# A change to a kernel

A Trainium2 kernel in raw Bass. Each change is traced through the code before it is run; then its result is given, and at the end why.

## The inputs

From the reference program:

~~~python
D_MODEL = 2048
BATCH = 1
SEQ = 256
DEPTH = 2
HEAD_DIM = 128
MIX_WIDTH = 2048
Q_BLOCK = 128
ROPE_THETA = 10000.0
EPS = 1e-6
MASKED = -1e30
FORCED = 1e9
NSA_HEADS = 8
NSA_KV_GROUPS = 2
NSA_CMP_LEN = 32
NSA_CMP_STRIDE = 16
NSA_CMP_HIDDEN = 256
NSA_SEL_LEN = 64
NSA_SEL_TOPN = 16
NSA_WINDOW = 512
DIFF_HEADS = 4
DIFF_QK_DIM = 64
DIFF_V_DIM = 128
DSA_HEADS = 12
DSA_KV_HEADS = 4
IDX_HEADS = 16
IDX_DIM = 64
DSA_TOPK_MAX = 256
MEM_HEADS = 4
MEM_LEN = 256
EVEN_SPLITS = (
    NSA_HEADS * HEAD_DIM,
    6 * NSA_KV_GROUPS * HEAD_DIM,
    NSA_HEADS * 3,
    NSA_HEADS * HEAD_DIM,
    DIFF_HEADS * 2 * DIFF_QK_DIM,
    DIFF_HEADS * 2 * DIFF_QK_DIM,
    DIFF_HEADS * DIFF_V_DIM,
    DIFF_HEADS * DIFF_V_DIM,
    MEM_HEADS * HEAD_DIM,
    MEM_HEADS * HEAD_DIM,
)
EVEN_IN = sum(EVEN_SPLITS)
ODD_IN = sum(ODD_SPLITS)
DEPTH_2 = 1
POOL_WIDTH = 1024
POOL_WINDOWS = (2, 4, 8, 16)
POOL_GROUPS = len(POOL_WINDOWS)
POOL_GROUP = POOL_WIDTH // POOL_GROUPS
def setup_inputs(seed=0):
    out = dict(first_inputs(seed))
    for name, value in second_inputs(seed + 1).items():
        if name != "x":
            out[name + "_2"] = value
    return out
def setup_inputs(seed=0):
    import zlib
    import numpy as np
    out = dict(_drawn_inputs(seed))
    spreads = {}
    factors = {'norm_gain': 3.049,
     'mem_norm_gain': 8.0,
     'mem_qk_gain': 8.0,
     'nsa_qk_gain': 8.0,
     'diff_qk_gain': 5.539,
     'diff_lambda': 7.103,
     'diff_subln_gain': 6.381,
     'dsa_qk_gain': 8.0,
     'g_mix_2': 4.806,
     'g_cross_2': 8.0,
     'g_mem_2': 8.0,
     'g_ffn_2': 64.0,
     'g_final_2': 7.839}
    for name, (base, spread) in spreads.items():
        noise = np.random.default_rng([zlib.crc32(name.encode()), seed]).standard_normal(out[name].shape)
        drawn = base * np.exp(spread * noise) if base else spread * noise
        out[name] = __import__('jax').numpy.asarray(drawn.astype(out[name].dtype))
    for name, factor in factors.items():
        out[name] = (out[name] * factor).astype(out[name].dtype)
    return out
~~~

## The kernel

This version passes the check below. Parts that the changes do not touch are left out, as marked.

~~~python
import math
from contextlib import ExitStack
import concourse.bass as bass
from concourse import mybir
import numpy as np
F32 = mybir.dt.float32
F32R = mybir.dt.float32r
BF16 = mybir.dt.bfloat16
I32 = mybir.dt.int32
U32 = mybir.dt.uint32
ALU = mybir.AluOpType
ACT = mybir.ActivationFunctionType
AX = mybir.AxisListType.X
P = 128
D = 2048
S = 256
NT = S // P
# ... lines 18 to 22 left out
RAW = 4
RAW_AT = 4096 + 4 * (NT * D + KC * 2 * S)
# ... lines 25 to 33 left out
def tables():
    f = np.float32
    out = {}
    out["ident"] = np.eye(P, dtype=f)
# ... lines 38 to 51 left out
    inv2 = (f(500000.0) ** (-np.arange(0, 32, 2, dtype=f) / f(32))).astype(f)
    out["inv2"] = np.tile(inv2[None], (P, 1))
# ... lines 54 to 84 left out
def build_in(nc, A, out, ctx):
    def sb(name, shape, dt=F32):
        return ctx.enter_context(nc.sbuf_tensor(name, shape, dt))
    def sem(name):
        return ctx.enter_context(nc.semaphore(name))
    ps = ctx.enter_context(nc.psum_tensor("ps", [P, 8, 512], F32))
    sb("to_2048", [P, 480])
    x = sb("x", [P, NT, D])
    hT = sb("hT", [P, KC, 2, S], F32R)
    hT_hi, hT_lo = hT[:, :, 0], hT[:, :, 1]
    w_lo = sb("w_lo", [P, RAW, 2048], F32R)
    w_hi = sb("w_hi", [P, RAW, 2048], F32R)
    raw = nc.alloc_sbuf_tensor_at("raw", [P, RAW, 2048], F32, offset=RAW_AT)
# ... lines 98 to 102 left out
    ident = sb("ident", [P, P])
# ... lines 104 to 107 left out
    small = sb("small", [P, 256])
# ... lines 109 to 117 left out
    landed = [sem(f"landed{s}") for s in range(RAW)]
    hi_done = sem("hi_done")
    lo_done = sem("lo_done")
# ... lines 121 to 152 left out
    mem_in = sem("mem_in")
    mem_half = sem("mem_half")
# ... lines 155 to 171 left out
    row_in = [sem(f"row_in{b}") for b in range(3)]
    row_used = sem("row_used")
    x_away = sem("x_away")
    x_back = sem("x_back")
# ... lines 176 to 181 stand in the diff
    fin_r = sem("fin_r")
    x_in = sem("x_in")
    fin_in = sem("fin_in")
    fin_sum = sem("fin_sum")
# ... lines 186 to 216 left out
    class Gemm:
        def __init__(self, w, c0, c1, dst, step=COLS, order=(0, 1, 2, 3)):
# ... lines 219 to 223 left out
            self.adds = dst is None
# ... lines 225 to 231 left out
    class OutGemm:
        def __init__(self, w, parts, columns):
# ... lines 234 to 237 left out
            for j, c, _, _ in self.steps[0] + self.steps[1]:
# ... lines 239 to 243 left out
    Y = W(0, NT, D)
    M_PROJ = Y[:, :, 0:1024]
# ... lines 246 to 253 left out
    RAWT, WINDOWS = W(10240, 4, S), Y[:, :, 0:1024]
# ... lines 255 to 264 left out
    g_memkv = [None, None]
    g_m = [None, None]
    g_out = [None, None]
    g_memkv[0] = Gemm(part("mem_w_kv", 0), 0, 1024, ("split2", MKV, MV[0]))
    g_memkv[1] = Gemm(part("mem_w_kv", 1), 0, 1024, ("split2", MKV1, MV1))
# ... lines 270 to 322 left out
    class Turn:
        def __init__(self, blocks, split=False, dve_only=False):
            self.first, self.blocks, self.split = len(turn_counts) - 1, blocks, split
# ... lines 326 to 347 left out
        return Turn(blocks, split=True)
# ... lines 349 to 396 left out
    for t in range(NT):
        for h in range(4):
            bu.append(dict(tile=t, nk=t + 1, kind="diff", q=[BQT[:, 2 * h + i, t * P:(t + 1) * P] for i in range(2)],
                           k=[BKT[:, h], BKT[:, h]],
                           v=[(lambda c_, h=h: B_PROJ[:, c_, 1024 + h * DH:1024 + (h + 1) * DH])],
                           mask=causal, dst=Y[:, t, 1024 + h * DH:1024 + (h + 1) * DH], gate=None))
# ... lines 403 to 417 left out
    plan["y0a"] = row_turn(Y, None, (2, 3))
# ... lines 419 to 422 left out
    def nsa_units(kv, comp):
        return plain_units(8, lambda h: AQT[:, h], lambda h: AKT[:, 2 * kv + h // 4],
                           lambda h: (lambda c_: A_PROJ[:, c_, EA_KV + 768 + 512 * kv + (h // 4) * DH:
                                                        EA_KV + 768 + 512 * kv + (h // 4 + 1) * DH]),
                           lambda t, h: Y[:, t, h * DH:(h + 2) * DH], mask=causal, causal_keys=True, kind="gated",
# ... lines 428 to 432 left out
    plan["y0b"] = row_turn(Y, None, (0, 1))
# ... lines 434 to 440 left out
    plan["y1a"] = row_turn(Y, None, (3,))
# ... lines 442 to 446 left out
    plan["ac"] = Attention(plain_units(
        12, lambda h: CQT[:, h], lambda h: CKT[h // 3],
        lambda h: (lambda c_: C_PROJ[:, c_, 2048 + (h // 3) * DH:2048 + (h // 3 + 1) * DH]),
        lambda t, h: Y[:, t, h * DH:(h + 2) * DH], mask=mask2, causal_keys=True, kind="silued",
        gate=lambda t, h: [C_PROJ[:, t, 3664 + (h + i) * DH:3664 + (h + i + 1) * DH] for i in range(2)]))
    plan["y1b"] = row_turn(Y, None, (0, 1, 2))
# ... lines 453 to 456 left out
    plan["ad"] = Attention(plain_units(
        8, lambda h: DQT[:, h], lambda h: DKT[:, h],
        lambda h: (lambda c_: D_PROJ[:, c_, 3072 + h * DH:3072 + (h + 1) * DH]),
        lambda t, h: Y[:, t, h * DH:(h + 2) * DH], mask=mask2, causal_keys=True, kind="dilated"), aside=True)
    plan["y2"] = row_turn(Y, None, (2, 3), shift=8)
    plan["mem2"] = row_turn(Y, G_MEM2)
# ... lines 463 to 465 left out
    plan["ax"] = Attention(plain_units(
        4, lambda h: XQT[:, h], lambda h: XKT[:, h],
        lambda h: (lambda c_: XKV[:, c_, 512 + h * DH:512 + (h + 1) * DH]),
        lambda t, h: Y[:, t, h * DH:(h + 2) * DH]))
    plan["y3"] = row_turn(Y, None, (0,))
    plan["x4"] = row_turn(Y, G_FFN)
# ... lines 472 to 494 left out
    ROWS = [W(22912, D), W(18432, D), x[:, 1]]
    HROW, GROW = W(20864, D), W(22912, D)
    x_kept = nc.dram_tensor("x_kept", (P, D), F32, kind="Internal").ap()
# ... lines 498 to 533 left out
    LAM = W(11264, 4, 64)
    GFIN = W(16384, D)
    XG, XG1 = W(4096, 1024), W(8192, D)
    posi = sb("posi", [P, NT], I32)
    inv2 = sb("inv2", [P, 16])
# ... lines 539 to 553 stand in the diff
            sp.dma_start(dst, it.src).then_inc(landed[n % RAW], 16)
            if n == RAW - 1:
                for t in range(NT):
                    sp.dma_start(x[:, t], A["x"][0, t * P:(t + 1) * P]).then_inc(x_in, 16)
        uu = A["w_u_t"]
        vv = A["w_v_2"][0].rearrange("(r c) d -> c r d", c=E1)
        for n, (what, q) in enumerate(order):
            of = uu if what == "U" else vv
            for m in range(QTR):
                e = QTR * n + m
                sp.wait_ge(item_used, n_static + e - 4 if e >= 4 else n_static + e - 3)
                sp.dma_start(raw_e[:, e % 5], of[q * QTR + m]).then_inc(landed_e[e % 5], 16)
        for t in range(NT):
            sp.wait_ge(dve_out, t + 1)
            sp.dma_start(out[0, t * P:(t + 1) * P, 1024:2048], x[:, t, 1024:2048]).then_inc(out_done, 16)
# ... lines 569 to 579 left out
    class Steps:
# ... lines 581 to 589 left out
        def meet(self):
            self.arrive()
            self.wait_all()
        def arrive(self):
            self.phase += 1
            self.eng.drain().then_inc(over, 1)
        def wait_all(self):
            self.eng.wait_ge(over, 3 * self.phase)
        def begin(self, g):
            self.slot, self.base = -1, g if isinstance(g, int) else 4 * g.first
# ... lines 600 to 602 left out
        def meet_at(self, slot):
            self.arrive()
# ... lines 605 to 620 left out
        def side(self, program, n):
            if program is not None:
                self.slot = n - self.base
                next(program, None)
        def rest(self, program):
            self.slot = 10 ** 6
            for _ in program:
                pass
    @block.tensor
    def _(pe):
        st = Steps(pe, None)
        turns = {}
        def turn_pair(name):
            if name not in turns:
                turns[name] = [turn_steps(plan[name]), 0]
            steps, pair = turns[name]
            if name == "mem0":
                pe.wait_ge(mem_half, 32)
                if pair >= 2:
                    pe.wait_ge(mem_in, 32)
            if name == "x0":
                pe.wait_ge(x_in, 32)
            if name == "mem2":
                pe.wait_ge(mem_in, 64)
            if name == "y0a" and pair == 0:
                pe.wait_ge(o_used, plan["ab"].first + len(plan["ab"].units))
            if name == "y0a" and pair == 0:
                st.take()
            if name == "y0b":
                pe.wait_ge(gated, 2 + pair)
            if name == "y1b":
                pe.wait_ge(o_used, plan["ac"].first + 6 + 2 * pair + 2)
            if name in ("x1", "x2"):
                pe.wait_ge(evac_dve, g_out[name == "x2"].dve0 + 4 + pair + 1)
            if name == "x3":
                pe.wait_ge(evac_dve, g_out2.dve0 + 8)
            if name == "y2" and pair == 0:
                attended(plan["ad"])
            next(steps)
            turns[name][1] += 1
        def gemm(g, side=None, turned=None, turning=None):
            n_full = sum(w == g.step for w in g.widths)
            def group(i, q, width, turned=None, turning=None, order=(0, 1, 2, 3)):
                par = (g.first + q) % 2
# ... lines 665 to 673 stand in the diff
                            hi, lo = hT_hi[:, c, t * P:(t + 1) * P], hT_lo[:, c, t * P:(t + 1) * P]
                            wh = w_hi[:, j, k * width:(k + 1) * width]
                            wl = w_lo[:, j, k * width:(k + 1) * width]
                            pe.matmul(o, hi, wh, start=(j + k == 0), stop=False)
# ... lines 678 to 684 stand in the diff
                    if side is not None:
                        st.side(side, 4 * (g.first + i) + j)
            def emptied(i):
                if not isinstance(i, int) or g.dve0 + i - 1 > 0:
                    if not g.adds:
                        pe.wait_ge(evac_act, i + (g.act0 - 1))
                    pe.wait_ge(evac_dve, i + (g.dve0 - 1))
            pairs = n_full // 2 if n_full >= 4 and side is None and not turned and not turning else 0
# ... lines 693 to 707 left out
        def out_part(g, p, rows=None, ahead=0, turning=None, side=None, after=None):
            first, sum0, steps = g.part(p)
            for _ in range(ahead):
                turn_pair(rows)
# ... lines 712 to 714 left out
            for m, (j, c, begins, ends) in enumerate(steps):
# ... lines 716 to 721 left out
                if g is g_out2 and p == 0:
                    pe.wait_ge(mix_lo, 4 * j + 4)
                pe.wait_ge(lo_done, n + 1)
                for k in range(4):
                    for t in range(NT):
                        o = ps[:, 2 * ((g.first + n_sum) % 2) + t, :]
                        hi, lo = hT_hi[:, 4 * j + k, t * P:(t + 1) * P], hT_lo[:, 4 * j + k, t * P:(t + 1) * P]
                        wh, wl = w_hi[:, n % RAW, k * COLS:(k + 1) * COLS], w_lo[:, n % RAW, k * COLS:(k + 1) * COLS]
# ... lines 730 to 734 left out
                if ahead and m == 0 and len(g.parts[p]) > ahead:
                    turn_pair(rows)
                if turning and m in turning[1]:
                    turn_pair(turning[0])
                st.side(side, n)
        def turn(T):
            for _ in turn_steps(T):
                pass
        def turn_steps(T):
            for b, (srcs, outs) in enumerate(T.blocks):
# ... lines 745 to 751 left out
                for i, s in enumerate(srcs):
                    rows, w = s.shape[0], s.shape[-1]
                    mm = pe.transpose(ps[0:w, 4 + n % 4, i * P:i * P + rows], s, ident[0:rows, 0:rows])
# ... lines 755 to 757 left out
        def scores(n):
# ... lines 759 to 762 left out
            for i in range(2):
                o = ps[:, u["bank"], i * w:(i + 1) * w]
                if u["mask"] is not None:
# ... lines 766 to 773 left out
        def attend(T):
            for _ in attend_steps(T):
                pass
        def attend_steps(T, started=None):
# ... lines 778 to 784 left out
            for r in range(N + 1):
# ... lines 786 to 788 left out
                if r < N:
# ... lines 790 to 799 left out
                    for i in range(len(u["v"])):
                        for c in range(u["nk"]):
                            mm = pe.transpose(ps[:, pt, m * P:(m + 1) * P],
                                              PB[:, n % 2, i, c * P:(c + 1) * P], ident[:])
# ... lines 804 to 841 left out
        def qk_phases():
            for _ in range(3):
                st.meet()
        def cmp_gemm(side):
            for j in range(2):
                pe.wait_ge(evac_act, cmp_act0 - 1 + j)
                pe.wait_ge(evac_dve, cmp_dve0 - 1 + j)
                for q in range(4):
                    n = 4 * cmp_first + 4 * j + q
                    pe.wait_ge(lo_done, n + 1)
                    pe.wait_ge(blk_lo, 4 * j + q + 1)
                    for l in range(8):
                        o = ps[0:32, 2 * ((cmp_first + j) % 2), 0:CMP_HID]
                        hi, lo = c_hi[:, q % 2, l * 32:l * 32 + 32], c_lo[:, q % 2, l * 32:l * 32 + 32]
                        wh = w_hi[:, n % RAW, l * CMP_HID:(l + 1) * CMP_HID]
                        wl = w_lo[:, n % RAW, l * CMP_HID:(l + 1) * CMP_HID]
# ... lines 858 to 863 left out
        def first_side():
# ... lines 865 to 869 left out
            yield from turn_steps(plan["raw"])
# ... lines 871 to 905 left out
        def compressed(r):
            if r == 5:
                pe.wait_ge(comp_soft, 2)
                for t in range(NT):
                    mm = pe.transpose(ps[:, 1, t * P:(t + 1) * P], PC[:, t], ident[:])
# ... lines 911 to 961 left out
        def index_side():
# ... lines 963 to 970 left out
            for v in range(16):
                t, b = v // 8, v % 8
                if v >= 2:
                    pe.wait_ge(relu_done, v - 1)
                for i in range(2):
                    mm = pe.matmul(ps[:, 4 + v % 2, i * S:(i + 1) * S], IQT[:, b, t * P:(t + 1) * P], IKZ[:, i],
                                   start=(i == 0), stop=True, skip_group_check=True)
                mm.then_inc(rel_ready, 1)
# ... lines 979 to 986 stand in the diff
        st.begin(g_m[0])
        gemm(g_m[0], side, turned="x0")
        st.rest(side)
        side = first_side()
# ... lines 991 to 999 left out
        for r, _ in enumerate(attend_steps(plan["as"], compressed_scores)):
# ... lines 1001 to 1019 left out
        gemm(g_in2, side, turned="x2")
# ... lines 1021 to 1023 left out
        gemm(g_xk, turned="mem2")
# ... lines 1025 to 1027 left out
        gemm(g_xq, side, turned="x3")
        st.rest(side)
        st.meet()
        turn(plan["xq"])
        st.meet()
        attend(plan["ax"])
        st.meet()
        turn(plan["y3"])
        st.meet()
        for j in range(4):
            n = 4 * co_first + j
            pe.wait_ge(lo_done, n + 1)
            for t in range(NT):
# ... lines 1041 to 1043 left out
                for k in range(4):
                    hi, lo = hT_hi[:, k, t * P:(t + 1) * P], hT_lo[:, k, t * P:(t + 1) * P]
                    wh, wl = w_hi[:, n % RAW, k * 512:(k + 1) * 512], w_lo[:, n % RAW, k * 512:(k + 1) * 512]
# ... lines 1047 to 1050 left out
        def scaled_pair(q):
            pe.wait_ge(rows_act, q + 1)
            pe.wait_ge(rows_dve, q + 1)
            turn_pair("x4")
# ... lines 1055 to 1071 left out
        for g in range(4):
# ... lines 1073 to 1075 left out
            for j in range(4):
                n = 4 * (pq_first + g) + j
                pe.wait_ge(lo_done, n + 1)
                if g == 0:
                    pe.wait_ge(turn_dve, turn_counts[plan["x4"].first + 2 * j + 2][1])
                for k in range(4):
                    for c in range(4):
# ... lines 1083 to 1087 left out
                        pe.matmul(o, w_hi[:, n % RAW, a:a + P], hT_hi[:, kc], start=first, stop=False,
                                  skip_group_check=True)
                        pe.matmul(o, w_hi[:, n % RAW, a:a + P], hT_lo[:, kc], start=False, stop=False,
                                  skip_group_check=True)
                        mm = pe.matmul(o, w_lo[:, n % RAW, a:a + P], hT_hi[:, kc], start=False, stop=last,
# ... lines 1093 to 1101 left out
        st.meet()
        def activations(i, s, q):
            e = u_first[q] - n_static + 4 * i + s
            pe.wait_ge(lo_done, 4 * i + (u_first[q] + s + 1))
# ... lines 1106 to 1127 left out
        def outputs(i, s, q, first, last):
            e = v_first[q] - n_static + 4 * i + s
            pe.wait_ge(lo_done, 4 * i + (v_first[q] + s + 1))
# ... lines 1131 to 1192 left out
    def sm(a, n=1):
        return small[:, a:a + n]
# ... lines 1195 to 1204 left out
    J_sub = head_jobs(Y, 1024, 4, DH, 2, 0.8, False)
# ... lines 1206 to 1215 left out
    def _(act):
        st = Steps(act, act_step)
# ... lines 1218 to 1220 left out
        def load(dst, src):
            act.dma_start(dst, src).then_inc(late_in, 16)
            late[0] += 16
        def loaded():
            act.wait_ge(late_in, late[0])
        def split(q, s, size):
            e = 4 * q + s - n_static if isinstance(q, int) else -1
            if e >= 0:
                act.wait_ge(item_used, n_static + e - 2)
                act.wait_ge(landed_e[e % 5], 16 * (e // 5) + 16)
                act.activation(hi_e[:, e % 3], raw_e[:, e % 5], ACT.Copy).then_inc(hi_done, 1)
                return
            act.wait_ge(landed[s], 16 * q + 16)
            act.activation(w_hi[:, s, 0:size], raw[:, s, 0:size], ACT.Copy).then_inc(hi_done, 1)
        deferred = []
        def settle():
            if deferred:
                n = deferred.pop() + 2
                split(n // 4, n % 4, items[n].size if n < n_static else 2048)
        def ahead(n, last=False):
# ... lines 1241 to 1245 left out
            split(n // 4, n % 4, items[n].size if n < n_static else 2048)
        turns = {}
        def turn_pair(name):
            if name not in turns:
                turns[name] = turn_steps(plan[name])
            next(turns[name])
        def gemm(g, side=None, turned=None, turning=None, rows=None):
            def evac(i):
# ... lines 1254 to 1256 left out
                par, w = (g.first + i) % 2, g.widths[i]
                dst = g.dst[1 + i][:, 0, 0:w] if isinstance(g.dst, tuple) else g.dst[:, 0, i * g.step:i * g.step + w]
                act.wait_ge(norm_r, norms[0])
                act.activation(dst, ps[:, 2 * par, 0:w], ACT.Copy, scale=sm(NR)).then_inc(evac_act, 1)
# ... lines 1261 to 1267 stand in the diff
                    if j == 1 and i > 0:
                        evac(i - 1)
                    if i == len(g.widths) - 1 and j == 3:
                        evac(i)
                    if turning and i == len(g.widths) - 1 and j in turning[1]:
                        turn_pair(turning[0])
                    st.side(side, 4 * (g.first + i) + j)
        def out_part(g, p, rows=None, fore=0, turning=None, side=None):
            first, sum0, steps = g.part(p)
            for _ in range(fore):
                turn_pair(rows)
            if rows == "y2":
                for t in range(NT):
                    act.dma_start(Y[:, t], A["mem_2"][t * P:(t + 1) * P]).then_inc(mem_in, 16)
            for m in range(len(steps)):
                ahead(first + m, m == len(steps) - 1)
                if fore and m == 0 and len(g.parts[p]) > fore:
                    turn_pair(rows)
                if turning and m in turning[1]:
                    turn_pair(turning[0])
                st.side(side, first + m)
        def norm_part(rows, slot, short):
            for t in range(NT):
                if slot == (0 if short else 1 + t):
                    act.activation(Y[:, t], rows[:, t], ACT.Square, accum_out=sm(NSUM + t)).then_inc(norm_sum, 1)
# ... lines 1293 to 1296 left out
        def turn(T):
            for _ in turn_steps(T):
                pass
        def turn_steps(T):
            for b, (srcs, outs) in enumerate(T.blocks):
                n = T.first + b
                if T.split:
                    act.wait_ge(turn_ready, n + 1)
                    for hi, lo, (c0, c1), gain in outs:
                        act.activation(hi, ps[:, 4 + n % 4, c0:c1], ACT.Copy,
                                       scale=1.0 if gain is None else gain).then_inc(turn_act, 1)
                elif n % 2 == 0:
                    act.wait_ge(turn_ready, n + 1)
                    for dst, (r0, r1), (c0, c1), scale in outs:
# ... lines 1311 to 1313 left out
                        act.activation(dst, src, ACT.Copy, scale=scale or 1.0).then_inc(turn_act, 1)
                if b % 2 == 1:
                    yield
        def attend(T):
            for _ in attend_steps(T):
                pass
        def attend_steps(T):
            N = len(T.units)
            lag = 2 if T.aside and T.rework else 1
            for r in range(N + lag):
# ... lines 1324 to 1334 left out
                if r >= lag:
# ... lines 1336 to 1342 left out
                    act.activation(PTB[:, n % 2, 0:m], ps[:, pt, 0:m * P].rearrange("p (m q) -> p m q", m=m),
                                   ACT.Copy).then_inc(pt_ready, 1)
                yield
        def squares(jobs, sq=SQ):
            for j, (src, n, dh, *_, where) in enumerate(jobs):
# ... lines 1348 to 1357 left out
        def qk(jobs, tables=(), mid=None, end=None):
            for _ in squares(jobs):
                pass
            loaded()
            st.meet()
            for dst, src in tables:
                load(dst, src)
# ... lines 1365 to 1368 left out
            loaded()
            st.meet()
            if end:
                end()
            st.meet()
        def silu(ap):
            act.activation(ap, ap, ACT.Silu)
        def gain_rows(pairs):
            for slot, ap in pairs:
                load(gsm[:, slot, 0:ap.shape[-1]], ap.partition_broadcast(P))
        def keys_side():
# ... lines 1380 to 1385 stand in the diff
            act.activation(sm(SS, tot), sm(SS, tot), ACT.Sqrt)
            yield from st.pair_at(AT_MK_HEADS)
            yield from st.pair_at(AT_MK_TURN)
            yield from st.until(AT_MK_TURN + 1)
            yield from turn_steps(plan["mk0"])
# ... lines 1391 to 1394 left out
        def odd_loads():
            act.wait_ge(gated, 3)
            load(MK[1], mk_kept)
            yield
            load(MV[1], mv_kept)
            yield
            gain_rows([(3, A["mem_qk_gain"][1, 0])])
            yield
            gain_rows([(0, A["dsa_qk_gain"][0, 0])])
            yield
            gain_rows([(1, A["dsa_qk_gain"][0, 1])])
            yield
            load(ROPE64_IN, A["rope64"])
        def memory_side(l):
            loaded()
# ... lines 1410 to 1415 left out
            if l == 0:
                for kept, src in ((mk_kept, MK1), (mv_kept, MV1)):
                    act.dma_start(kept, src).then_inc(kv_out, 16)
                gain_rows([(0, A["diff_qk_gain"][0, 0]), (1, A["diff_qk_gain"][0, 1]), (2, A["nsa_qk_gain"][0, 2])])
                load(LAM.rearrange("p a b -> p (a b)"),
                     A["diff_lambda"][0].rearrange("a b -> (a b)").partition_broadcast(P))
                load(ROPE64, A["rope64"])
                load(ROPE_A, A["rope128"])
                load(PET, A["pe_t"])
                load(W2, A["cmp_w2"])
                load(ROPE_C, A["rope_cmp"])
                load(VIS, A["cmp_vis"])
            yield from st.pair_at(AT_MEM_HEADS)
            silu(M_PROJ[:, :, 512:1024])
            loaded()
            yield from st.pair_at(AT_MEM_TURN)
            if l == 0:
                gain_rows([(3, A["nsa_qk_gain"][0, 3])])
# ... lines 1434 to 1437 left out
        def block(m):
            if m >= 2:
                act.wait_ge(item_used, 4 * cmp_first + m - 1)
            act.activation(c_hi[:, m % 2], WINDOWS[:, m // 4, m % 4 * S:(m % 4 + 1) * S], ACT.Copy).then_inc(blk_hi, 1)
        def first_side():
# ... lines 1443 to 1445 left out
            yield from turn_steps(plan["raw"])
            loaded()
# ... lines 1448 to 1465 left out
            gain_rows([(2, A["diff_subln_gain"][0])])
# ... lines 1467 to 1470 left out
            gain_rows([(j, A["nsa_qk_gain"][0, j]) for j in range(2)])
# ... lines 1472 to 1495 left out
            loaded()
# ... lines 1497 to 1504 left out
            loaded()
# ... lines 1506 to 1537 left out
        def compressed(r):
# ... lines 1539 to 1541 left out
            if r == 6:
                act.wait_ge(comp_mm, 2)
                act.activation(PCT, ps[:, 1, 0:2 * P].rearrange("p (t k) -> p t k", t=NT), ACT.Copy
                               ).then_inc(comp_turned, 1)
        def pool_loads():
            load(WPOOL.rearrange("p (g c) e -> p g c e", g=4),
                 A["w_pool_2"][0].rearrange("g (c p) e -> p g c e", p=P))
            yield
            load(POOLM, A["pool"].rearrange("p s g t -> p (s g) t"))
            yield
            load(sm(176, 8), A["pool_scale_2"])
# ... lines 1553 to 1556 left out
            load(inv2[:], A["inv2"])
        def pool_side():
            yield from st.until(AT_ANGLES - 1)
            loaded()
# ... lines 1561 to 1566 left out
            for b in range(2):
                act.activation(MIXT[:, 2 * b:2 * b + 2], ps[:, 4 + b, :].rearrange("p (a t) -> p a t", a=2), ACT.Copy)
            load(COUNT, A["dil_count"])
            load(W(16896, NT, S), A["dil_mask"])
            yield from st.until(AT_DQ - 1)
            loaded()
# ... lines 1573 to 1580 left out
            for c in range(8):
                act.wait_ge(mix_ready, c // 2 + 1)
                act.activation(hT_hi[:, c], ps[:, 4 + c // 2, (c % 2) * S:(c % 2 + 1) * S], ACT.Copy,
# ... lines 1584 to 1586 left out
        def index_side():
            yield from memory_side(1)
            yield from st.until(AT_ROPE - 1)
            loaded()
# ... lines 1591 to 1612 left out
            load(ROPE_IN, A["rope128"])
# ... lines 1614 to 1616 left out
            loaded()
# ... lines 1618 to 1620 left out
            act.activation(sm(SS, tot), sm(SS, tot), ACT.Sqrt)
            yield from st.pair_at(AT_HEADS)
            yield from st.until(AT_C_SILU)
            act.wait_ge(evac_act, g_cz.act0 + 3)
            act.wait_ge(evac_dve, g_cz.dve0 + 3)
            for t in range(NT):
                silu(C_PROJ[:, t, 3664:5200])
# ... lines 1628 to 1643 stand in the diff
        side = keys_side()
        st.begin(g_m[0])
        gemm(g_m[0], side, turned="x0", rows=x)
        st.rest(side)
        side = first_side()
# ... lines 1649 to 1666 left out
        for r, _ in enumerate(attend_steps(plan["as"])):
# ... lines 1668 to 1684 left out
        gemm(g_in2, side, turned="x2", rows=x)
# ... lines 1686 to 1688 left out
        gemm(g_xk, turned="mem2", rows=Y)
# ... lines 1690 to 1692 left out
        gemm(g_xq, side, turned="x3", rows=x)
        st.rest(side)
        st.meet()
        turn(plan["xq"])
        st.meet()
        attend(plan["ax"])
        st.meet()
        turn(plan["y3"])
        st.meet()
        load(IOTA, A["iota"])
        load(GROW, A["ffn_row"].partition_broadcast(P))
        for j in range(2):
            load(SKN[:, j], A["sub_keys"][j])
        def squared(j):
            act.wait_ge(evac_dve, co_dve0 + j + 1)
            for t in range(NT):
                act.activation(Y[:, t, j * 512:(j + 1) * 512], x[:, t, j * 512:(j + 1) * 512], ACT.Square,
# ... lines 1710 to 1716 left out
        loaded()
# ... lines 1718 to 1721 left out
        def scale_rows(q):
            act.activation(Y[:, 0, q * 512:(q + 1) * 512], x[:, 0, q * 512:(q + 1) * 512], ACT.Copy, scale=sm(NR)
                           ).then_inc(rows_act, 1)
        for q in range(4):
            scale_rows(q)
            if q in (1, 2):
                turn_pair("x4")
        settle()
        turn_pair("x4")
        def pq_evac(g):
            act.wait_ge(item_used, 4 * (pq_first + g) + 4)
            act.activation(PQT[:, 4 * g:4 * g + 2], ps[:, 2 * (g % 2), :].rearrange("p (a t) -> p a t", a=2),
                           ACT.Copy).then_inc(evac_act, 1)
        def take_scores(g):
            act.wait_ge(key_ready, 2 * g + 1)
            act.activation(SC[:, 0, 4 * g:4 * g + 4], ps[:, 4 + 2 * g % 4, :].rearrange("p (a t) -> p a t", a=4),
                           ACT.Copy).then_inc(key_act, 1)
        for g in range(4):
            for j in range(4):
                ahead(4 * (pq_first + g) + j, g == 3 and j == 3)
                if g + j == 0:
                    turn_pair("x4")
# ... lines 1744 to 1752 left out
        st.meet()
# ... lines 1754 to 1757 left out
        def u_split(i, s, q):
            split(i + (u_first[q] // 4 + (s + 2) // 4), (s + 2) % 4, 2048)
        def keep(i, s):
            act.wait_ge(gate_used, 4 * i + (s + 3))
            act.wait_ge(gates_out[s % 2], 32 * i + 16 * (s // 2 + 1))
            act.activation(STAGE[:, s % 2].rearrange("p (e t) -> p e t", t=TG),
                           ps[:, 2 + 2 * (s % 2):4 + 2 * (s % 2), :].rearrange("p a (t e) -> p e (a t)", t=TG // 2)[:, QTR:E1],
                           ACT.Copy).then_inc(kept, 1)
# ... lines 1766 to 1773 left out
        def high(i, s, q):
            if not isinstance(i, int) or 4 * i + s >= 4 or q > LASTU:
                act.wait_ge(item_used, 4 * i + (v_first[q] + s - 3))
            if q > LASTU and isinstance(i, int) and i + s == 0:
                act.wait_ge(weighed, PIECES + 2 * QTR)
            if q == 0 and isinstance(i, int) and i + s == 0:
                act.wait_ge(gate_used, 2 + STEPS)
            act.activation(C[s][:, 0:SD], CTS[q % 2][:, bass.ds(4 * i + s, 1)].rearrange("p a t -> p (a t)"),
                           ACT.Copy).then_inc(c_hi_done, 1)
        def u_part(q):
# ... lines 1784 to 1796 left out
            for s in range(RAW):
                if q == 0 and s == RAW - 2:
# ... lines 1799 to 1801 left out
                    act.activation(IOTA_B, IOTA.unsqueeze(2).broadcast_to([P, P, 2]), ACT.Copy).then_inc(paired, 1)
# ... lines 1803 to 1813 left out
        for pair, keys in ((E1B, E1T), (E2B, E2T)):
            act.activation(pair, keys[:, 0:SD].rearrange("p (u j) -> p u j", j=2), ACT.Copy).then_inc(paired, 1)
# ... lines 1816 to 1821 left out
        for q in range(PARTS):
            def v_step(i, s, last=False):
# ... lines 1824 to 1827 left out
                if not (last and s >= 2 and q == PARTS - 1):
                    split(i + (v_first[q] // 4 + (s + 2) // 4), (s + 2) % 4, 2048)
# ... lines 1830 to 1864 left out
        def left(t, src):
            act.wait_ge(fin_r, t + 1)
            act.activation(x[:, t, 0:1024], src, ACT.Copy, scale=sm(136 + t)).then_inc(act_out, 1)
# ... lines 1868 to 1889 left out
    def _(pool):
# ... lines 1891 to 1922 left out
    def _(dve):
        st = Steps(dve, dve_step)
# ... lines 1925 to 1928 left out
        def split(q, s, size):
            dve.wait_ge(hi_done, 4 * q + (s + 1))
            e = 4 * q + s - n_static if isinstance(q, int) else -1
            if e >= 0:
                dve.tensor_tensor(lo_e[:, e % 5], raw_e[:, e % 5], hi_e[:, e % 3].bitcast(F32),
                                  ALU.subtract).then_inc(lo_done, 1)
                return
            dve.tensor_tensor(w_lo[:, s, 0:size], raw[:, s, 0:size], w_hi[:, s, 0:size].bitcast(F32),
                              ALU.subtract).then_inc(lo_done, 1)
        deferred = []
        def settle():
            if deferred:
                n = deferred.pop() + 2
                split(n // 4, n % 4, items[n].size if n < n_static else 2048)
        def ahead(n, last=False):
# ... lines 1944 to 1948 left out
            split(n // 4, n % 4, items[n].size if n < n_static else 2048)
        turns = {}
        def turn_pair(name):
            if name not in turns:
                turns[name] = turn_steps(plan[name])
            next(turns[name])
        def gemm(g, side=None, turned=None, turning=None, normed=False):
            def evac(i):
# ... lines 1957 to 1961 left out
                        e = dve.tensor_tensor(xs, xs, ps[:, 2 * par + t, 0:w], ALU.add)
                else:
                    dst = g.dst[1 + i][:, 1, 0:w] if isinstance(g.dst, tuple) else g.dst[:, 1, i * g.step:i * g.step + w]
                    e = dve.tensor_scalar(dst, ps[:, 2 * par + 1, 0:w], sm(NR + 1), None, ALU.mult)
                e.then_inc(evac_dve, 1)
# ... lines 1967 to 1973 stand in the diff
                    if j == 1 and i > 0:
                        evac(i - 1)
                    if i == len(g.widths) - 1 and j == 3:
                        evac(i)
                    if turning and i == len(g.widths) - 1 and j in turning[1]:
                        turn_pair(turning[0])
                    st.side(side, 4 * (g.first + i) + j)
        def out_part(g, p, rows=None, fore=0, turning=None, side=None):
# ... lines 1982 to 1989 left out
            for _ in range(fore):
                turn_pair(rows)
            for m in range(len(steps)):
# ... lines 1993 to 1998 left out
                if fore and m == 0 and len(g.parts[p]) > fore:
                    turn_pair(rows)
                if turning and m in turning[1]:
                    turn_pair(turning[0])
                st.side(side, first + m)
        def norm_part(slot, short):
            if slot == (1 if short else 3):
                norms[0] += 1
                dve.wait_ge(norm_sum, 2 * norms[0])
                dve.tensor_scalar(sm(NSUM, 2), sm(NSUM, 2), 1.0 / D, EPS, ALU.mult, ALU.add).then_inc(norm_var, 1)
# ... lines 2009 to 2012 left out
        def turn(T):
            for _ in turn_steps(T):
                pass
        def turn_steps(T):
            for b, (srcs, outs) in enumerate(T.blocks):
                n = T.first + b
                if T.split:
                    for m, (hi, lo, (c0, c1), gain) in enumerate(outs):
                        dve.wait_ge(turn_act, turn_counts[n + 1][0])
                        src = ps[:, 4 + n % 4, c0:c1]
                        if gain is None:
                            dve.tensor_tensor(lo, src, hi.bitcast(F32), ALU.subtract).then_inc(turn_dve, 1)
                        else:
                            dve.scalar_tensor_tensor(out=lo, in0=src, scalar=gain, in1=hi.bitcast(F32),
                                                     op0=ALU.mult, op1=ALU.subtract).then_inc(turn_dve, 1)
# ... lines 2028 to 2039 left out
        def attend(T):
            for _ in attend_steps(T):
# ... lines 2042 to 2101 left out
        def rotate(*args):
            for _ in rotate_steps(*args):
                pass
        def rotate_steps(src, dst, n, dh, C, Sn, r=None, rows=P, ta=TA, tb=TB_):
            half = dh // 2
            if r is not None:
# ... lines 2108 to 2112 left out
            nc_ = hv(W(ta, n * dh)[0:rows], n) if r is None else dst
# ... lines 2114 to 2230 left out
        def block(m):
            dve.wait_ge(blk_hi, m + 1)
            dve.tensor_tensor(c_lo[:, m % 2], WINDOWS[:, m // 4, m % 4 * S:(m % 4 + 1) * S], c_hi[:, m % 2].bitcast(F32),
                              ALU.subtract).then_inc(blk_lo, 1)
# ... lines 2235 to 2238 left out
            yield from turn_steps(plan["raw"])
# ... lines 2240 to 2310 left out
        def compressed(r):
# ... lines 2312 to 2332 left out
            if r in (9, 10, 12, 13):
# ... lines 2334 to 2336 left out
                for h in range(4 * g, 4 * g + 4):
                    y = Y[:, t, h * P:(h + 1) * P]
# ... lines 2339 to 2345 left out
            if r in (15, 17, 18):
                t, cols = ((0, (0, 1024)), None, (1, (0, 512)), (1, (512, 1024)))[r - 15]
                dve.wait_ge(o_used, plan["as"].first + r - 2)
                y = Y[:, t, cols[0]:cols[1]]
                dve.tensor_tensor(y, y, A_PROJ[:, t, EA_Z + cols[0]:EA_Z + cols[1]], ALU.mult).then_inc(gated, 1)
        def rotate_part(c0):
            for t in range(NT):
# ... lines 2353 to 2361 left out
                dve.tensor_tensor(x1, r[0], r[1], ALU.subtract)
                done(dve.tensor_tensor(x2, r[2], r[3], ALU.add))
        def pool_side():
# ... lines 2365 to 2369 left out
            for t in range(NT):
                e = dve.tensor_scalar(ang[:, t], inv2[:], sm(184 + t), None, ALU.mult)
# ... lines 2372 to 2410 left out
            for c in range(8):
                dve.wait_ge(mix_hi, c - c % 2 + 2)
                dve.scalar_tensor_tensor(out=hT_lo[:, c], in0=ps[:, 4 + c // 2, (c % 2) * S:(c % 2 + 1) * S],
                                         scalar=sm(176 + c), in1=hT_hi[:, c].bitcast(F32), op0=ALU.mult,
                                         op1=ALU.subtract).then_inc(mix_lo, 1)
# ... lines 2416 to 2475 left out
                done(dve.tensor_scalar(a[t], a[t], TAKEN / 2, MASKED, ALU.is_gt, ALU.mult))
                done(dve.tensor_tensor(mask2[:, t], a[t], causal[:, t], ALU.min))
            yield from heads
            st.hand()
# ... lines 2480 to 2487 stand in the diff
        dve.wait_ge(const_in, 32)
        dve.tensor_copy(causal[:], W(SCR, NT, S))
        done(dve.tensor_copy(identb[:], W(SCR + 1024, P)))
        gemm(g_memkv[1], turning=("x0", (0, 1, 2)))
# ... lines 2492 to 2508 left out
        for r, _ in enumerate(attend_steps(plan["as"])):
# ... lines 2510 to 2525 left out
        gemm(g_in2, side, turned="x2", normed=True)
# ... lines 2527 to 2529 left out
        gemm(g_xk, turned="mem2", normed=True)
# ... lines 2531 to 2533 left out
        gemm(g_xq, side, turned="x3", normed=True)
        st.rest(side)
        st.meet()
        turn(plan["xq"])
        st.meet()
        attend(plan["ax"])
        st.meet()
        turn(plan["y3"])
        st.meet()
# ... lines 2543 to 2552 left out
        dve.tensor_scalar(sm(NSUM, 2), sm(NSUM, 2), 1.0 / D, EPS, ALU.mult, ALU.add).then_inc(norm_var, 1)
# ... lines 2554 to 2556 left out
        def scale_rows(q):
            dve.tensor_scalar(Y[:, 1, q * 512:(q + 1) * 512], x[:, 1, q * 512:(q + 1) * 512], sm(NR + 1), None, ALU.mult
                              ).then_inc(rows_dve, 1)
        for q in range(4):
            scale_rows(q)
            if q in (1, 2):
                turn_pair("x4")
        settle()
        turn_pair("x4")
# ... lines 2566 to 2586 left out
        def choose():
# ... lines 2588 to 2611 left out
            done(dve.tensor_scalar(by_8, by_8, 1.0, 1.0, ALU.max, ALU.subtract))
            done(dve.scalar_tensor_tensor(out=by_8, in0=by_4, scalar=6.0, in1=by_8, op0=ALU.subtract, op1=ALU.max))
            done(dve.scalar_tensor_tensor(out=by_8, in0=place, scalar=48.0, in1=by_8, op0=ALU.subtract, op1=ALU.max))
# ... lines 2615 to 2621 left out
            dve.tensor_tensor(RANKB[:, 1].rearrange("p t h k -> p (t h k)"), place, by_4, ALU.subtract)
# ... lines 2623 to 2690 left out
        for _ in choosing:
# ... lines 2692 to 2833 left out
        def variance(t):
            dve.wait_ge(fin_sum, 4 * t + 4)
            done(dve.tensor_reduce(sm(136 + t), sm(128 + 4 * t, 4), AX, ALU.add))
            dve.tensor_scalar(sm(136 + t), sm(136 + t), 1.0 / D, EPS, ALU.mult, ALU.add).then_inc(fin_var, 1)
# ... lines 2838 to 2913 left out
~~~

## The check

Each version is built for the chip and then run in the instruction-level simulator with its race detector on. The run must end, and the outputs must be finite and agree with the reference within bounds. A version can fail by a data race, a semaphore race, a deadlock, NaN or inf, wrong values, a read of memory that it has not written, or a refusal by the build. The simulator fills memory that was never written with NaN and refuses most reads of bytes that still belong to an earlier tile. The race detector takes semaphore waits and drains, with what follows from them, as order. Queue order serves between TensorE's matmuls and transposes, except in the row-tile case below; on another engine it does not order a compute instruction's write after an earlier compute instruction's read, whatever the distance. It also counts as data races, when nothing orders them, two engines on one PSUM bank and 32-partition quadrant, reads included; two matmuls from different row tiles of one tiling mode into one bank and quadrant; and two Pool instructions in which different Q7 cores both read or both write the same 16 partitions, the cores being counted from each operand's start partition. A wait on an engine's compute instruction covers its earlier compute instructions. Most reads of SBUF or PSUM bytes last written under another tensor's name are refused, padding included.

## Change 1, to the kernel above

~~~diff
--- before.py
+++ after.py
@@ -176,6 +176,8 @@
     row_gelu = sem("row_gelu")
     row_c = sem("row_c")
     joined = sem("joined")
+    half_hi = sem("half_hi")
+    half_lo = sem("half_lo")
     gated = sem("gated")
     fin_g = sem("fin_g")
     fin_mul = sem("fin_mul")
@@ -539,15 +541,13 @@
     block = ctx.enter_context(nc.Block())
     @block.sync
     def _(sp):
-        for c, landing in ((0, mem_half), (D // 2, mem_in)):
-            for t in range(NT):
-                sp.dma_start(Y[:, t, c:c + D // 2], A["mem"][t * P:(t + 1) * P, c:c + D // 2]).then_inc(landing, 16)
+        for t in range(NT):
+            sp.dma_start(Y[:, t, 0:D // 2], A["mem"][t * P:(t + 1) * P, 0:D // 2]).then_inc(mem_half, 16)
         for n in range(n_static):
             it = items[n]
-            if n == 0:
-                sp.wait_ge(mem_half, 32)
-            if n == 2:
-                sp.wait_ge(mem_in, 32)
+            if n == 1:
+                for t in range(NT):
+                    sp.dma_start(Y[:, t, D // 2:D], A["mem"][t * P:(t + 1) * P, D // 2:D]).then_inc(mem_in, 16)
             if n >= RAW:
                 sp.wait_ge(item_used, n - RAW + 1)
             dst = raw[:, n % RAW, 0:it.size]
@@ -665,9 +665,15 @@
                 for j in range(4):
                     if turned:
                         pe.wait_ge(turn_dve, turn_counts[plan[turned].first + 2 * j + 2][1])
-                    pe.wait_ge(lo_done, 4 * i + (4 * g.first + j + 1))
+                    opening = g is g_memkv[0] and isinstance(i, int) and i + j == 0
+                    if opening:
+                        pe.wait_ge(half_lo, 1)
+                    else:
+                        pe.wait_ge(lo_done, 4 * i + (4 * g.first + j + 1))
                     n = 4 * g.first + j
                     for k in range(4):
+                        if opening and k == 2:
+                            pe.wait_ge(lo_done, 1)
                         c = 4 * order[j] + k
                         for t in range(NT):
                             o = ps[:, 2 * par + t, 0:width]
@@ -678,7 +684,7 @@
                             pe.matmul(o, hi, wl, start=False, stop=False)
                             mm = pe.matmul(o, lo, wh, start=False, stop=(j == 3 and k == 3))
                     mm.then_inc(item_used, 1)
-                    if turned and j == 0:
+                    if turned and (j == 0 or turned == "mem0" and j == 1):
                         turn_pair(turned)
                     if turning and j in turning[1]:
                         turn_pair(turning[0])
@@ -979,8 +985,8 @@
                 if v % 2 == 1:
                     yield
         st.meet()
-        for _ in range(3):
-            turn_pair("mem0")
+        turn_pair("mem0")
+        turn_pair("mem0")
         gemm(g_memkv[0], turned="mem0")
         gemm(g_memkv[1], turning=("x0", (0, 1, 2)))
         side = keys_side()
@@ -1261,7 +1267,7 @@
             for i in range(len(g.widths)):
                 for j in range(4):
                     ahead(4 * (g.first + i) + j, i == len(g.widths) - 1 and j == 3)
-                    if turned and i + j == 0:
+                    if turned and (i + j == 0 or turned == "mem0" and i == 0 and j == 1):
                         turn_pair(turned)
                     if rows is not None:
                         norm_part(rows, 4 * i + j, len(g.widths) == 1)
@@ -1380,6 +1386,7 @@
             act.wait_ge(evac_act, g_memkv[1].act0 + 2)
             act.wait_ge(evac_dve, g_memkv[1].dve0 + 2)
             yield from squares(J_mk)
+            loaded()
             yield from st.until(AT_MK_ROOTS - 1)
             yield from st.pair_at(AT_MK_ROOTS)
             tot = sum(j[1] for j in J_mk)
@@ -1628,16 +1635,17 @@
                 yield
         load(ident[:], A["ident"])
         load(gains[:], A["gains"])
-        gain_rows([(3, A["mem_qk_gain"][0, 0]), (1, A["mem_qk_gain"][0, 1]), (2, A["mem_qk_gain"][1, 1])])
+        act.activation(sm(250), sm(251), ACT.Copy)
         loaded()
         st.meet()
+        turn_pair("mem0")
+        act.wait_ge(landed[0], 16)
+        act.activation(w_hi[:, 0, 0:1024], raw[:, 0, 0:1024], ACT.Copy).then_inc(half_hi, 1)
+        act.activation(w_hi[:, 0, 1024:2048], raw[:, 0, 1024:2048], ACT.Copy).then_inc(hi_done, 1)
+        turn_pair("mem0")
         act.dma_start(W(SCR, NT, S), A["causal"]).then_inc(const_in, 16)
         act.dma_start(W(SCR + 1024, P), A["ident"]).then_inc(const_in, 16)
-        act.activation(sm(144), sm(145), ACT.Copy)
-        turn_pair("mem0")
-        turn_pair("mem0")
-        split(0, 0, 2048)
-        turn_pair("mem0")
+        gain_rows([(3, A["mem_qk_gain"][0, 0]), (1, A["mem_qk_gain"][0, 1]), (2, A["mem_qk_gain"][1, 1])])
         deferred.append(-1)
         gemm(g_memkv[0], turned="mem0", rows=Y)
         gemm(g_memkv[1], turning=("x0", (0, 1, 2)))
@@ -1967,7 +1975,7 @@
             for i in range(len(g.widths)):
                 for j in range(4):
                     ahead(4 * (g.first + i) + j, i == len(g.widths) - 1 and j == 3)
-                    if turned and i + j == 0:
+                    if turned and (i + j == 0 or turned == "mem0" and i == 0 and j == 1):
                         turn_pair(turned)
                     if normed:
                         norm_part(4 * i + j, len(g.widths) == 1)
@@ -2480,8 +2488,12 @@
         dve.memset(small[:], 0.0)
         st.meet()
         turn_pair("mem0")
-        turn_pair("mem0")
-        split(0, 0, 2048)
+        dve.wait_ge(half_hi, 1)
+        dve.tensor_tensor(w_lo[:, 0, 0:1024], raw[:, 0, 0:1024], w_hi[:, 0, 0:1024].bitcast(F32), ALU.subtract
+                          ).then_inc(half_lo, 1)
+        dve.wait_ge(hi_done, 1)
+        dve.tensor_tensor(w_lo[:, 0, 1024:2048], raw[:, 0, 1024:2048], w_hi[:, 0, 1024:2048].bitcast(F32), ALU.subtract
+                          ).then_inc(lo_done, 1)
         turn_pair("mem0")
         deferred.append(-1)
         gemm(g_memkv[0], turned="mem0", normed=True)
~~~

### Trace

**Step 1. The hunks.**
- @176: new semaphores `half_hi`, `half_lo`.
- @539, SP: the `mem_in` loads of `Y[:, t, 1024:2048]` move to `n == 1`. SP's waits on `mem_half` and `mem_in` go.
- @665, PE `group`: the opening step of `g_memkv[0]` waits `half_lo` ≥ 1, then `lo_done` ≥ 1 at `k == 2`.
- @678, PE: an extra `turn_pair` at `j == 1` for "mem0".
- @979, PE: two "mem0" pairs before the gemm instead of three.
- @1261, ACT `gemm`: extra pair at `i == 0, j == 1`.
- @1380, ACT `keys_side`: a `loaded()` after `squares(J_mk)`.
- @1628, ACT opening: the dummy copy becomes `sm(250)` ← `sm(251)` and moves before `loaded()` and `st.meet()`. The slot 0 split is done in halves. `gain_rows` and the `const_in` loads move later. Two pairs instead of three.
- @1967, DVE `gemm`: extra pair at `i == 0, j == 1`.
- @2480, DVE opening: the `w_lo[:, 0]` subtraction is done in halves, with two pairs before the gemm.

**Step 2. The moved dummy activation: who writes `small[:, 251]` before it is read?**
`sm(a)` is `small[:, a:a + n]` and `small` is `[P, 256]`, so columns 250 and 251 are in bounds. The printed first writer is DVE:
`dve.memset(small[:], 0.0)`, then `st.meet()`.

Before the change ACT ran `loaded(); st.meet(); ...; act.activation(sm(144), sm(145), ACT.Copy)`. `meet` is `arrive()` (`drain().then_inc(over, 1)`) followed by `wait_ge(over, 3 * self.phase)`. At phase 1 that needs the drains of PE, ACT and DVE. DVE's drain follows the memset, so the old dummy was ordered after it.

ACT's stream is now:
1. `load(ident)`, `late_in` += 16
2. `load(gains)`, `late_in` += 16
3. `act.activation(sm(250), sm(251), ACT.Copy)`
4. `loaded()`, `late_in` ≥ 32
5. `st.meet()`

No wait precedes item 3. The two `dma_start` calls wait on nothing, and the first ACT wait in the printed stream is item 4. On DVE the memset carries no increment, and its first signal is the drain inside `st.meet()`. ACT observes that drain only at item 5.

The reverse order is also absent: DVE waits on `over` only after the memset. The context lines just above both hunks end the preceding function (`yield` on ACT) or are left out (DVE, lines before the memset). Nothing printed puts a wait there.

So ACT reads `small[:, 251]` and writes `small[:, 250]` while DVE writes all 256 columns, with no semaphore or drain between them in either direction. The Trainium skill, "Trainium Architecture — The Big Picture", states that engines run in parallel, synchronize only through semaphores, and that unsynchronized access to the same memory is a hazard. The missing order holds on every schedule.

**Step 3. Which report comes first?**
If the memset executes first, the activation's read and write meet an earlier DVE write that is not ordered before them, which is a data race. If the activation executes first, column 251 is unwritten and reads as NaN, and the memset then overwrites column 250 unordered, which is again a race unless the read itself is refused first. ACT has two DMA issues ahead of the activation. In the printed lines the memset is DVE's first instruction. The memset landing first is therefore the likelier order.

**Step 4. Pair counts for "mem0".**
The PE wait `turn_counts[first + 2*j + 2]` for j = 0..3 implies 8 blocks, or 4 pairs.
- PE: previously 3 + 1 (j = 0). Now 2 + j = 0 + j = 1 gives 4, provided `turned` reaches only the first group. The call site is left out.
- ACT: previously 3 + 1. Now 2 + 2 = 4.
- DVE: the old hunk has `turn_pair`, `turn_pair`, `split`, `turn_pair`, giving 3 + 1. The new one has one pair, the halves, one pair, then 2 in the gemm, giving 4.

Step j needs pair j turned. PE issues pair 2 after j = 0 and pair 3 after j = 1, ahead of j = 2 and j = 3. The counts agree on all three engines.

**Step 5. The halves.**
`g_memkv[0]` covers 1024 columns, and a slot of 2048 holds four k-pieces, so `width` = 512.
- k = 0, 1 read `w_hi/w_lo[:, 0, 0:1024]`. PE waits `half_lo` ≥ 1, and DVE incremented it after `half_hi` ≥ 1, which follows ACT's first copy.
- k = 2, 3 read 1024:2048, behind `lo_done` ≥ 1, which follows `hi_done` ≥ 1.
- `raw[:, 0]` is covered by `act.wait_ge(landed[0], 16)` and reaches DVE through `half_hi`.

`hi_done` and `lo_done` each still gain 1 for item 0, so later thresholds stand: j = 1 waits `lo_done` ≥ 2. The new semaphores each have one increment and a wait for 1. All operands are in SBUF, with the dtypes of `split`. Slot 0 is refilled at n = 4 behind `item_used` ≥ 1, which follows both halves.

**Step 6. A cycle of waits?**
The ACT order is pair 0, halves, pair 1, then `ahead` at j = 0, pair 2, `ahead` at j = 1, pair 3. The body of `ahead` is partly left out. With `deferred` = −1, `settle` splits item 1, and the splits run two ahead.

PE's j = 0 needs pair 0 and the halves, both issued before the gemm on ACT and DVE. ACT's pair 2 needs PE's transposes, which come after j = 0 and `mem_in` ≥ 32. The splits ahead of it, items 1 and 2, need only `landed[1]` and `landed[2]`, which SP issues without waits for n < 4. j = 1 needs `lo_done` ≥ 2, produced before DVE's pair 2. Pair 3 follows j = 1 on PE, and j = 2 needs item 2 and pair 2, both earlier on ACT and DVE. No cycle appears.

**Step 7. SP's removed waits.**
PE keeps `wait_ge(mem_half, 32)` and, for pair ≥ 2, `wait_ge(mem_in, 32)`. Each is the full count of two DMAs. The later `mem_in` increments (to 64) come in `out_part` for "y2", long after.

ACT's `norm_part(rows=Y)` squares all of `Y[:, t]` at slot `1 + t`. In the loop this follows `turn_pair`, and at slot 1 ACT has waited on `turn_ready` for pairs 2 and 3. Those follow PE's `mem_in` wait, so the read is covered. The removed SP waits also chained `mem_half` into `landed`, and no printed reader depends on that chain.

**Step 8. Moved loads.**
`gain_rows` adds 48, taking `late_in` to 80. The new `loaded()` in `keys_side` waits for the full 80 before `pair_at(AT_MK_ROOTS)`, which is how DVE is reached. The earlier wait for 32 precedes these increments in ACT's stream. The DVE readers of `gsm` are left out. `const_in` is still awaited with `dve.wait_ge(const_in, 32)`.

**Step 9. Weighing.**
The unordered access to `small[:, 250:252]` between ACT's dummy copy and DVE's memset sits in the first instructions of the kernel and exists on every schedule. It ranks first. A refusal of an unwritten read of column 251 is possible if ACT runs ahead. The other places close or rest on unseen lines. The forecast is a data race.

Verdict before the run: it fails with a data race (chance of passing: 6 in 100).

### Result

The version failed with a data race.

~~~text
RaceCondition: Single-core race (core 0)
READ(small) without proper synchronization with prior op WRITE(small) which is DVE instruction #1, but this READ is only synchronized with DVE instructions through #0.
Prior Instruction I-21147 : DVE Memset out=[dt.float32@small_set:[[256, 128], [1, 256]]] mode=Const constant=0 
Current Instruction I-17458 : ACT Activation out=[dt.float32@small_set+250:[[256, 128], [1, 1]]] in=[dt.float32@small_set+251:[[256, 128], [1, 1]], 0, 1, 0] func=ActivationFunctionType.Copy 
~~~

## Trying a fix

Step 2 found it: the READ(small) is ACT's `act.activation(sm(250), sm(251), ACT.Copy)`, offset +251, and the prior WRITE is DVE instruction #1, `dve.memset(small[:], 0.0)`; ACT is synchronized only through #0. The copy needs DVE's first drain, which `st.meet()` supplies.

~~~diff
--- before.py
+++ after.py
@@ -1636,7 +1636,7 @@
         load(ident[:], A["ident"])
         load(gains[:], A["gains"])
-        act.activation(sm(250), sm(251), ACT.Copy)
         loaded()
         st.meet()
+        act.activation(sm(250), sm(251), ACT.Copy)
         turn_pair("mem0")
         act.wait_ge(landed[0], 16)
~~~

After `st.meet()` ACT has seen DVE's drain, so column 251 holds zero and the write of column 250 follows the memset. The copy still precedes the first pair and the split halves. No count or space changes. The first fault stopped the run at its start, so the halves, the moved `mem_in` loads and the late gain rows are still untested; left-out readers of `gsm` or of columns 250 and 251 are the main risk. Chance of passing: 82 in 100.

The patched version passed the check.

The pass confirms that no race on `small` remains and that the split halves, the pair counts, SP's loads and the moved `gain_rows` hold together in the simulator; no hunk was tested alone, and the patched version was not run on a chip. The patch cures the fault. It gives up the copy's place ahead of `loaded()` and `st.meet()`. An increment on the memset, with an ACT wait before the copy, was another place to mend.

## Why change 1 failed

The deciding rule is the check's: the race detector takes semaphore waits and drains, with what follows from them, as order between engines. Before the change the dummy copy stood after ACT's `st.meet()`, whose wait for `over` ≥ 3 included the drain that follows DVE's memset.

The Trainium skill, "Trainium Architecture — The Big Picture", calls unsynchronized access to the same memory a real hazard. On a chip the copy could read column 251 before the memset and write column 250 after it, leaving a stale value. No printed line names column 250, but the values of `NR`, `NSUM` and `SS` and other users of `small` are left out, so harm is unsettled (not run).

The trace in hindsight. Step 2 decided it. One aside in step 2 is false: the lines just above DVE's memset are not left out but printed, and they end the preceding function with `yield from heads` and `st.hand()`; the step's conclusion stands. The message settles step 3's doubt: the report is a race on the read, not an unwritten read. Step 4 rested on the left-out call of `group`, step 5's `width` = 512 on the unprinted `COLS`, step 6 on the body of `ahead`, and step 8 on the unseen readers of `gsm`. The patched version keeps the halves, the pair counts, SP's loads and the moved `gain_rows`, and its pass agrees with what those steps concluded, in the simulator. The trace named no second fault, and the runs showed none.

To carry over. When an instruction moves ahead of a barrier such as `st.meet()`, even a dummy copy whose result seems unused, find which other instructions write its operands or read what it writes, and check that semaphore waits or drains still keep it and them in the order that the program needs.
